# A change to a kernel

A Trainium2 kernel in raw Bass. Each change is traced through the code before it is run; then its result is given, and at the end why.

## The inputs

From the reference program:

~~~python
D_MODEL = 1024
BATCH = 1
SEQ = 1024
DEPTH = 1
DEC_BATCH = 1
DEC_SEQ = 64
PAST_LEN = 2048
CHUNK = 64
HEAD_DIM = 64
N_HEADS_A = 8
N_IDX_HEADS = 8
IDX_DIM = 64
TOPK_MAX = 256
N_HEADS_B = 8
N_KV_B = 2
GROUP_B = N_HEADS_B // N_KV_B
WINDOW = 128
WINDOW_CHUNKS = WINDOW // CHUNK
NUM_BUCKETS = 32
MAX_DISTANCE = 1024
D_FF = 4 * D_MODEL
EPS = 1e-6
Q_BLOCK = 128
NEG_INF = -1e30
WIDTH_A = N_HEADS_A * HEAD_DIM
WIDTH_B = N_HEADS_B * HEAD_DIM
SPLITS = (WIDTH_A, HEAD_DIM, HEAD_DIM, N_IDX_HEADS * IDX_DIM, IDX_DIM, N_IDX_HEADS,
          WIDTH_B, N_KV_B * HEAD_DIM, N_KV_B * HEAD_DIM, D_MODEL, D_MODEL)
IN_COLS = sum(SPLITS)
kernel_name = 'hybrid_stream_dsa_swa_step'
_drawn_inputs = setup_inputs
def setup_inputs(seed: int = 0) -> dict:
    key = jax.random.key(seed)
    ks = jax.random.split(key, 24)
    f32 = jnp.float32
    def nrm(k, shape, s):
        return jax.random.normal(k, shape, f32) * s
    w_c = min(WINDOW, PAST_LEN)
    return {
        'x_prompt': nrm(ks[0], (BATCH, SEQ, D_MODEL), 1.0),
        'x_sample': nrm(ks[1], (DEC_BATCH, DEC_SEQ, D_MODEL), 1.0),
        'cache_k_a': nrm(ks[2], (DEPTH, DEC_BATCH, PAST_LEN, HEAD_DIM), 1.0),
        'cache_v_a': nrm(ks[3], (DEPTH, DEC_BATCH, PAST_LEN, HEAD_DIM), 1.0),
        'cache_kidx': nrm(ks[4], (DEPTH, DEC_BATCH, PAST_LEN, IDX_DIM), 1.0),
        'cache_k_win': nrm(ks[5], (DEPTH, DEC_BATCH, w_c, N_KV_B, HEAD_DIM), 1.0),
        'cache_v_win': nrm(ks[6], (DEPTH, DEC_BATCH, w_c, N_KV_B, HEAD_DIM), 1.0),
        'c_prompt': nrm(ks[7], (BATCH, D_MODEL), 1.0),
        'c_sample': nrm(ks[8], (DEC_BATCH, D_MODEL), 1.0),
        'w_ada': nrm(ks[9], (DEPTH, D_MODEL, 6 * D_MODEL), 0.5 * D_MODEL ** -0.5),
        'b_ada': nrm(ks[10], (DEPTH, 6 * D_MODEL), 0.02),
        'g_norm1': 1.0 + nrm(ks[11], (DEPTH, D_MODEL), 0.05),
        'w_in': nrm(ks[12], (DEPTH, D_MODEL, IN_COLS), D_MODEL ** -0.5),
        'w_oa': nrm(ks[13], (DEPTH, WIDTH_A, D_MODEL), WIDTH_A ** -0.5),
        'w_ob': nrm(ks[14], (DEPTH, WIDTH_B, D_MODEL), WIDTH_B ** -0.5),
        'w_out': nrm(ks[15], (DEPTH, D_MODEL, D_MODEL), D_MODEL ** -0.5),
        'sinks': nrm(ks[16], (DEPTH, N_HEADS_B), 1.0),
        'rel_table': nrm(ks[17], (NUM_BUCKETS, N_HEADS_A + N_HEADS_B), 0.5),
        'g_norm2': 1.0 + nrm(ks[18], (DEPTH, D_MODEL), 0.05),
        'w_up': nrm(ks[19], (DEPTH, D_MODEL, D_FF), D_MODEL ** -0.5),
        'w_down': nrm(ks[20], (DEPTH, D_FF, D_MODEL), D_FF ** -0.5),
        'g_final': 1.0 + nrm(ks[21], (D_MODEL,), 0.05),
    }
def setup_inputs(seed=0):
    import zlib
    import numpy as np
    out = dict(_drawn_inputs(seed))
    spreads = {}
    factors = {'cache_k_a': 3.769,
     'cache_v_a': 3.176,
     'cache_kidx': 3.468,
     'sinks': 22.651,
     'rel_table': 4.677}
    for name, (base, spread) in spreads.items():
        noise = np.random.default_rng([zlib.crc32(name.encode()), seed]).standard_normal(out[name].shape)
        drawn = base * np.exp(spread * noise) if base else spread * noise
        out[name] = jnp.asarray(drawn.astype(out[name].dtype))
    for name, factor in factors.items():
        out[name] = (out[name] * factor).astype(out[name].dtype)
    return out
~~~

## The kernel

This version passes the check below. Parts that the changes do not touch are left out, as marked.

~~~python
from contextlib import ExitStack, contextmanager
import concourse.bass as bass
from concourse import mybir
F32 = mybir.dt.float32
F32R = mybir.dt.float32r
I32 = mybir.dt.int32
ALU = mybir.AluOpType
ACT = mybir.ActivationFunctionType
AX = mybir.AxisListType.X
P = 128
DM = 1024
SEQ = 1024
# ... lines 13 to 15 left out
HD = 64
# ... lines 17 to 24 left out
TOK = SEQ + DEC
KT = DM // P
NT = 9
NBLK = SEQ // P
SKEYS = PAST + DEC
GROUPS = [(0, 364), (364, 362), (726, 362)]
ACTW = KT * TOK
# ... lines 32 to 34 left out
T_QA, T_KV, T_QI, T_KI, T_QB, T_KB, T_VB, T_GATE, NTILE = 0, 4, 5, 9, 10, 14, 15, 16, 32
# ... lines 36 to 42 left out
SEL_W = _o + SKEYS
# ... lines 44 to 48 left out
SEL_BITS = 32
# ... lines 50 to 77 left out
    units = []
# ... lines 79 to 110 left out
def hybrid_step(nc, x_prompt, x_sample, cache_k_a, cache_v_a, cache_kidx, cache_k_win, cache_v_win,
# ... lines 112 to 115 left out
    with ExitStack() as ctx:
        ARENA, ARENA_AT = 53200, 16512
        ctx.enter_context(nc.sbuf_tensor("arena", [P, ARENA], F32))
        def at(name, shape, dt, off):
            size = 1
            for s in shape[1:]:
                size *= s
            assert off + size <= ARENA, name
            return nc.alloc_sbuf_tensor_at(name, shape, dt, offset=ARENA_AT + 4 * off)
        A, B, C = 0, 2 * ACTW, 4 * ACTW
        W = 5 * ACTW
        S = W + 6 * 1024
# ... lines 128 to 131 left out
        def keep(name, shape, dt=F32):
            size = 1
            for s in shape[1:]:
                size *= s
            t = at(name, shape, dt, small[0])
            small[0] += -(-size // 8) * 8
            return t
# ... lines 139 to 144 left out
        modT = keep("modT", [P, 48, 2])
        gain1 = keep("gain1", [P, KT, 2])
        gain2 = keep("gain2", [P, KT, 2])
# ... lines 148 to 155 stand in the diff
        mid_sq = keep("mid_sq", [P, NT])
        mid_rstd = keep("mid_rstd", [P, NT])
        key_bits = keep("key_bits", [P, NSEL], I32)
# ... lines 159 to 174 left out
        rden = keep("rden", [P, 4, 2])
        sink_b = keep("sink_b", [P, 8])
        sink_pair = keep("sink_pair", [P, 4])
# ... lines 178 to 187 stand in the diff
        vec_rows = at("vec_rows", [80, P], F32, B + 14336)
        table_sb = at("table_sb", [NBUCKETS, 16], F32, B + 14464)
        onehot = at("onehot", [NBUCKETS, RELS], F32, B + 14480)
        bias_rows = at("bias_rows", [16, RELS], F32, A)
        mod_rows = at("mod_rows", [2, 2 * DM], F32, C)
        x_tok = [at(f"x_tok{s}", [P, DM], F32, x_at) for s, x_at in
                 enumerate((C + 6144, C + 7168, B + 8192, B + 9216, z_out_at, z_out_at + 1024))]
        h_hi = at("h_hi", [P, KT, TOK], F32R, A)
        h_lo = at("h_lo", [P, KT, TOK], F32R, A + ACTW)
        kI_hi = at("kI_hi", [P, TOK], F32R, B)
        kI_lo = at("kI_lo", [P, TOK], F32R, B + 1088)
        kIS_hi = at("kIS_hi", [P, PAST], F32R, B + 2176)
        kIS_lo = at("kIS_lo", [P, PAST], F32R, B + 4224)
# ... lines 201 to 226 left out
        probT = [at(f"probT{s}", [P, 4 * P], F32, A + 15168 + 512 * s) for s in range(2)]
        y_tok = [at(f"y_tok{s}", [P, NT, P], F32, (A + 16192, W + 2112, A + 1152)[s]) for s in range(3)]
        y_hi = [at(f"y{b}_hi", [P, 4, TOK], F32R, B + ACTW * n) for n, b in enumerate("AB")]
        y_lo = [at(f"y{b}_lo", [P, 4, TOK], F32R, B + ACTW * n + 4352) for n, b in enumerate("AB")]
        kAS_hi = at("kAS_hi", [P, PAST], F32R, B + ACTW)
        kAS_lo = at("kAS_lo", [P, PAST], F32R, B + ACTW + 2048)
        biasS = at("biasS", [P, SKEYS], F32, B + ACTW + 4096)
        tok_raw = [at(f"tok_raw{m}", [P, TOK], F32, (B + 7424, A + 9728, A + 10816)[m]) for m in range(3)]
        kA_raw = at("kA_raw", [P, TOK], F32, B + 6336)
        cacheA = at("cacheA", [P, 16, 2, HD], F32, B + 12416)
        kb_tok = at("kb_tok", [P, NT, P], F32, B + 4288)
        kB_hi = at("kB_hi", [P, 2, TOK], F32R, C)
        kB_lo = at("kB_lo", [P, 2, TOK], F32R, C + 2176)
# ... lines 240 to 245 stand in the diff
        kB_raw = at("kB_raw", [P, 2, TOK], F32, B + 15232)
        m_hi = at("m_hi", [P, KT, TOK], F32R, A)
        m_lo = at("m_lo", [P, KT, TOK], F32R, A + ACTW)
        gate = [at(f"gate{s}", [P, 2, TOK], F32, C + 2 * TOK * s) for s in range(2)]
        mixA = [at(f"mixA{s}", [P, 364], F32, C + 4352 + 368 * s) for s in range(2)]
        mixB = [at(f"mixB{s}", [P, 364], F32, C + 5088 + 368 * s) for s in range(2)]
        mixS = [at(f"mixS{s}", [P, 364], F32, C + 5824 + 368 * s) for s in range(2)]
        xT = at("xT", [P, KT, TOK], F32, C)
        h2_hi = at("h2_hi", [P, KT, TOK], F32R, B)
        h2_lo = at("h2_lo", [P, KT, TOK], F32R, B + ACTW)
        sq_sum = at("sq_sum", [P, TOK], F32, B + ACTW + 5 * TOK)
        sq_tmp = at("sq_tmp", [P, 2, TOK], F32, B + ACTW + 6 * TOK)
# ... lines 258 to 269 left out
        psum = ctx.enter_context(nc.psum_tensor("psum", [P, 8, 512], F32))
        psum_w = psum[:, :, :].rearrange("p b c -> p (b c)")
        def bank(b, n=512, rows=slice(0, P)):
            return psum_w[rows, 512 * b:512 * b + n]
        zT = nc.dram_tensor("zT_scratch", (NTILE * P, TOK), F32, kind="Internal")
# ... lines 275 to 277 left out
        def sem(name):
            if name not in names:
                names[name] = ctx.enter_context(nc.semaphore(name))
            return names[name]
        block = ctx.enter_context(nc.Block())
        units = attention_units()
# ... lines 284 to 286 left out
        NA = starts[4]
# ... lines 288 to 336 left out
        def q_groups(n):
            grp = pieces[n][0]
            last = TOK if grp == NSEL - 1 else P * (SEL_BLOCKS[grp] + 1)
            return 3 * (n // PER_PAIR) + next(g + 1 for g, (c0, w) in enumerate(GROUPS) if last <= c0 + w)
# ... lines 341 to 348 stand in the diff
            spans = [(a - c0, e - c0, (SEQ - Q0) * odd + a - Q0)]
            if c0 + n > SEQ:
                spans.append((SEQ - c0, n, 2 * (SEQ - Q0) + DEC * odd))
# ... lines 352 to 357 left out
        def _(sp):
            jobs = Count()
            raw_in = sem("raw_in0"), sem("raw_in1")
            def twice(dst, make_src, signal):
                for half in range(2):
# ... lines 363 to 370 stand in the diff
                sp.dma_start(vec_rows[r0:r0 + n, :], bass.AP(src.tensor, 0, [[P, n], [1, P]])).then_inc(sem("vec_in"), 16)
            sp.dma_start(sink_b[:, :], bass.AP(sinks.tensor, 0, [[0, P], [1, 8]])).then_inc(sem("sink_in"), 16)
            def load_ada(n, slot):
                sp.dma_start(ada_w[slot][:, :, :],
                             bass.AP(w_ada.tensor, n * 512, [[6 * DM, P], [P * 6 * DM, KT], [1, 512]]))\
# ... lines 376 to 386 left out
            for n in range(4):
                load_x(n)
                if n >= 2:
                    sp.wait_ge(sem("ada_used"), n - 1)
# ... lines 391 to 399 left out
            def cols(w, width, col, k=KT):
                return bass.AP(w.tensor, col, [[width, P], [P * width, k], [1, 1024 // k]])
# ... lines 402 to 404 left out
            def project(t0, trips):
                with loop(sp, trips, {jobs: 2}) as i:
                    for u in range(2):
# ... lines 408 to 420 stand in the diff
            load_tile(T_QI, 1)
            for t in range(2, NT):
# ... lines 423 to 425 left out
            load_tile(IDX_TILES[0], 0)
            sp.wait_ge(sem("h_lo_done"), NT)
            for half in range(2):
                sp.dma_start(cacheI[:, :, half, :], cache_kidx[0, 0].rearrange("(t p) d -> p t d", p=P))\
                    .then_inc(sem("cacheI_in"), 16)
            load_tile(IDX_TILES[1], 1)
            load_tile(IDX_TILES[2], 0)
            stored = sem("out_stored")
# ... lines 434 to 437 left out
            load_tile(IDX_TILES[3], 1)
            project(0, 2)
            project(10, 3)
            def load_tok(m):
                t = (T_KV, T_KB, T_VB)[m]
                sp.dma_start(tok_raw[m][:, :], bass.AP(zT, t * P * TOK, [[TOK, P], [1, TOK]])).then_inc(sem(f"tok_in{m}"), 16)
            sp.wait_ge(sem("thresh_ready"), 1)
# ... lines 445 to 462 stand in the diff
                sp.wait_ge(sem(f"z_stored{slot}"), 16 * 15)
            for m in range(1, 3):
                load_tok(m)
            sp.dma_start(cacheV[:, :, :], cache_v_a[0, 0].rearrange("(t p) d -> p t d", p=P)).then_inc(sem("cacheV_in"), 16)
            def load_q(hh):
                if hh:
                    sp.wait_ge(sem("q_split"), hh)
                row = T_QA * P + hh * HD if hh < 8 else T_QB * P + (hh - 8) * HD
                twice(lambda r: q_raw[r, :], lambda half: bass.AP(zT, row * TOK, [[TOK, HD], [1, TOK]]), sem("q_in"))
            def load_bias(pair):
                for half in range(2):
                    hh = 2 * pair + half
                    if pair:
                        sp.wait_ge(sem("biased"), starts[pair - 1] + (8, 12)[half])
                    sp.dma_start(biasA[half][:, :], bass.AP(relF, hh * RELS + REL0 - (SEQ - P) - (P - 1), [[1, P], [1, SEQ]]))\
                        .then_inc(sem(f"biasA_in{half}"), 16)
# ... lines 479 to 497 left out
            for pair in range(1, 5):
                load_q(2 * pair)
                load_q(2 * pair + 1)
# ... lines 501 to 503 left out
            for half in range(2):
                r = slice(64 * half, 64 * half + 64)
                sp.dma_start(kwin_d[:, :, half, :], cache_k_win[0, 0]).then_inc(sem("kwin_in"), 16)
                sp.dma_start(kB_raw[r, :, :], bass.AP(zT, T_KB * P * TOK, [[TOK, HD], [HD * TOK, 2], [1, TOK]]))\
                    .then_inc(sem("kB_in"), 16)
            sp.dma_start(vwin[:, :], wide(cache_v_win)).then_inc(sem("vwin_in"), 16)
            sp.wait_ge(sem("y_done"), NA)
            for half in range(2):
# ... lines 512 to 519 stand in the diff
                           for m, w in enumerate((w_oa, w_ob))])
            def load_gates(i, u):
                for g in range(2):
# ... lines 523 to 532 stand in the diff
            load_gates(0, 1)
            mixed = Count(6)
            with loop(sp, 3, {jobs: 2, mixed: 6}) as i:
                for u in range(2):
                    load_mix_w(i + 1, u)
                    sp.wait_ge(sem("mixed"), mixed.n + (3 * u + 3))
                    load_gates(i + 1, u)
            def load_out(i, u):
                load_w(u, [(tiles(u), cols(w_out, DM, i * (2 * P) + P * u))])
# ... lines 542 to 544 left out
            sp.dma_start(xT[:, :, :], bass.AP(xTd, 0, [[TOK, P], [P * TOK, KT], [1, TOK]])).then_inc(sem("xT_in"), 16)
# ... lines 546 to 555 left out
            sp.dma_start(g_fin[:, :], bass.AP(g_final.tensor, 0, [[0, P], [1, DM]])).then_inc(sem("gfin_in"), 16)
# ... lines 557 to 562 left out
            sp.wait_ge(sem("out_stored"), 16 * 12)
        @block.gpsimd
        def _(pl):
# ... lines 566 to 568 left out
            pl.sem_inc(sem("w_split"), 2)
            def split(slot, dmas=1):
                j = jobs.next()
                pl.wait_ge(sem(f"raw_in{slot}"), raw_in[slot].next(16 * dmas))
                pl.wait_ge(sem("w_used"), j)
                pl.sem_inc(sem("split_begun"), 1)
                pl.tensor_copy(w_hi[slot][:, :], w_raw[slot][:, :]).then_inc(sem("w_hi_made"), 1)
                pl.wait_ge(sem("w_hi_made"), hi_made.next())
                pl.tensor_tensor(w_lo[slot][:, :], w_raw[slot][:, :], w_hi[slot][:, :].bitcast(F32),
                                 ALU.subtract).then_inc(sem("w_split"), 1)
            def splits(trips, body, dmas=1):
                per = {jobs: body, hi_made: body, raw_in[0]: 8 * body * dmas, raw_in[1]: 8 * body * dmas}
                with loop(pl, trips, per):
                    for u in range(body):
                        split(u % 2, dmas)
            split(0)
            for t in range(NT):
                n = P if t < NBLK else DEC
                pl.wait_ge(sem("h_hi_done"), t + 1)
                pl.tensor_tensor(h_lo[:, :, t * P:t * P + n], h_f[t % 2][:, :, 0:n],
                                 h_hi[:, :, t * P:t * P + n].bitcast(F32), ALU.subtract).then_inc(sem("h_lo_done"), 1)
            for n in range(1, 6):
# ... lines 591 to 610 stand in the diff
                pl.tensor_tensor(q[64:P, :], q_raw[64:P, ::-1], q[64:P, :].bitcast(F32), ALU.subtract)\
                    .then_inc(sem("q_split"), 1)
                pl.wait_ge(sem("q_split"), hh + 1)
                if hh % 2 == 1:
                    pair = hh // 2
                    if pair >= 2:
                        pl.wait_ge(sem("piece_made"), through(starts[pair - 1]))
                    for half in range(2):
                        pl.tensor_copy(q_pair[pair_slot(pair)][:, 64 * half:64 * half + 64],
                                       q_hl[q_slot(hh - 1 + half)][:, 0:DEC].bitcast(F32)).then_inc(sem("q_pair_done"), 1)
                    pl.wait_ge(sem("q_pair_done"), hh + 1)
            splits(4, 2, dmas=2)
            splits(4, 2)
            split(0)
            for k in range(1, KT, 2):
                pl.wait_ge(sem("h2_hi_done"), k + 1)
# ... lines 627 to 632 left out
        def _(pe):
            uses = Count()
            jobs = Count()
            def group_product(slot, kt, wk, wc, a_hi, a_lo, ak, c0, n, b, first=False, ready=None):
# ... lines 637 to 639 left out
                for m, (k, a) in enumerate(zip(wk, ak)):
                    if ready:
                        ready(a)
                    for p, (w, x) in enumerate(((whi, a_hi), (whi, a_lo), (wlo, a_hi))):
                        ins = pe.matmul(bank(b, n), w[:, k, wc], x[:, a, c0:c0 + n],
                                        start=(m == 0 and p == 0), stop=(m == len(wk) - 1 and p == 2))
                    if first and m == 0:
                        pe.wait_ge(sem("acc_full"), uses.n)
                        pe.sem_inc(sem("w_used"), 1)
                ins.then_inc(sem("acc_full"), 1)
# ... lines 650 to 664 stand in the diff
            n_rel = RELS // 5
            for m in range(5):
                ins = pe.matmul(bank(m, n_rel, slice(0, 16)), table_sb[:, :], onehot[:, n_rel * m:n_rel * (m + 1)],
                                start=True, stop=True)
            ins.then_inc(sem("rel_made"), 1)
            pe.wait_ge(sem("ident_in"), 16)
            pe.wait_ge(sem("vec_in"), 16 * 5)
            pe.transpose(bank(7, 80), vec_rows[:, :], ident[0:80, 0:80]).then_inc(sem("vec_turned"), 1)
            pe.wait_ge(sem("silu_done"), 1)
            def ada(n, in_count, slot):
# ... lines 675 to 679 left out
                ins.then_inc(sem("ada_used"), 1)
# ... lines 681 to 693 left out
            def turn_mod(c0, n, out_count):
# ... lines 695 to 698 left out
                ins.then_inc(sem("mod_turned"), 1)
# ... lines 700 to 712 left out
            pe.wait_ge(sem("mod_done"), 1)
            def turn_cache(raw, m, signal):
                for k in range(8):
# ... lines 716 to 728 stand in the diff
            project_tile(1)
            pe.wait_ge(sem("kIS_lo_done"), 1)
            turn_cache(cacheI, 1, "cacheI_turned")
# ... lines 732 to 737 left out
            def beside_step(pr, step):
                g, k = divmod(step, KT)
# ... lines 740 to 751 left out
                if k == 0 and g == 0:
                    pe.wait_ge(sem("acc_full"), uses.n)
                    pe.sem_inc(sem("w_used"), 1)
# ... lines 755 to 760 left out
            for n, (grp, h, _, c0, w) in enumerate(pieces):
# ... lines 762 to 770 left out
                for cc in range(0, w, 512):
                    wc = min(512, w - cc)
                    out = bank(2 * (n % 2) + cc // 512, wc)
                    for p in range(2):
                        if grp < NSEL - 1:
                            keys = (kI_hi, kI_lo)[p][:, cc:cc + wc]
                        elif c0 + cc < PAST:
# ... lines 778 to 782 left out
                for step in range(steps_done(pr, m - 1), steps_done(pr, m)):
                    beside_step(pr, step)
            pe.wait_ge(sem("relu_done"), NPIECE)
# ... lines 786 to 819 stand in the diff
                    pe.wait_ge(sem("kAS_lo_done"), 1)
                turn_cache(cacheA, m, "cacheA_turned")
# ... lines 822 to 833 left out
            def logits(u):
# ... lines 835 to 838 left out
                else:
                    q0 = TOK - P - P * u["blk"]
                    hh = [8 * (u["br"] == "b") + h for h in u["heads"]]
                    pe.wait_ge(sem("q_split"), hh[-1] + 1)
# ... lines 843 to 887 left out
            def turn_probs(u, g, tiles):
# ... lines 889 to 894 left out
                ins.then_inc(sem(f"turned{s}"), 1)
            def weigh(u, g, before, tiles):
# ... lines 897 to 899 left out
                for m, (lane, kb) in enumerate(tiles):
# ... lines 901 to 904 left out
            def turn_outputs(pair, part):
                pe.wait_ge(sem("y_done"), starts[pair + 1])
                for g, tl in units[starts[pair + 1] - 1]["turn"][part:part + 1]:
                    s, k = g % 2, g // 2
                    pe.wait_ge(sem(f"turn_read{s}"), k)
                    for m, t in enumerate(tl):
                        n = P if t < NBLK else DEC
                        ins = pe.transpose(bank(4 + s)[:, m * P:m * P + n], y_tok[pair_slot(pair)][0:n, t, :], ident[0:n, 0:n])
                    ins.then_inc(sem(f"turned{s}"), 1)
            def weigh_all(u):
                groups = u["groups"]
                if u["n"] >= 2:
                    pe.wait_ge(sem("y_done"), u["n"] - 1)
                for k, (g, before, tiles) in enumerate(groups):
# ... lines 919 to 924 stand in the diff
                n = u["n"]
                pe.wait_ge(sem("probs_made"), n + 1)
                for g, _, tiles in u["groups"][:2]:
# ... lines 928 to 933 stand in the diff
                    weigh_all(u)
                for pair, part in turned_after(n):
                    turn_outputs(pair, part)
                if n + 1 == NA:
                    pe.wait_ge(sem("kwin_in"), 32)
                    pe.wait_ge(sem("piece_biased"), through(NA))
# ... lines 940 to 1007 left out
        def _(ac):
            zs = Count()
# ... lines 1010 to 1018 left out
            ac.activation(sig_c[:, :], vecT[:, 64:80], ACT.Sigmoid).then_inc(sem("sig_done"), 1)
            ac.wait_ge(sem("swap_in"), 16)
            ac.activation(swap_r[:, :], swap[:, :], ACT.Copy, scale=-NEG_R).then_inc(sem("swap_r_done"), 1)
            ac.sem_inc(sem("ada_out"), 1)
            ac.sem_inc(sem("bank_free"), NBANK)
            for s in range(2):
                ac.sem_inc(sem(f"z_stored{s}"), (32, 16)[s])
            def ada_out(n, slot):
                ac.wait_ge(sem("ada_used"), n + 1)
                ac.activation(mod_rows[:, bass.ds(n * 512, 512)] if not isinstance(n, int) else mod_rows[:, n * 512:n * 512 + 512],
                              bank(6 + slot, 512, slice(0, 2)), ACT.Copy).then_inc(sem("ada_out"), 1)
            def x_stats(t):
# ... lines 1031 to 1039 left out
                ac.activation(xT_out[t % 2][:, :, 0:n], bank(0, 1024).rearrange("p (k c) -> p k c", k=KT)[:, :, 0:n],
                              ACT.Copy).then_inc(sem("xT_staged"), 1)
# ... lines 1042 to 1045 left out
            for t in range(NT):
                n = P if t < NBLK else DEC
                ac.wait_ge(sem("h_f_done"), t + 1)
                ac.activation(h_hi[:, :, t * P:t * P + n], h_f[t % 2][:, :, 0:n], ACT.Copy).then_inc(sem("h_hi_done"), 1)
# ... lines 1050 to 1052 left out
            def z_tile(u, before, dst, select=False):
                ac.wait_ge(sem(f"z_stored{u}"), before)
                for g, (c0, n) in enumerate(GROUPS):
                    ac.wait_ge(sem("acc_full"), uses.next() + 1)
                    ac.activation(z_out[:, u, c0:c0 + n], bank(3 * u + g, n), ACT.Copy).then_inc(sem("bank_free"), 1)
                    if select and g != 1:
                        count_signs()
                ac.wait_ge(sem("bank_free"), uses.n + NBANK)
                ac.dma_start(dst, z_out[:, u, :]).then_inc(sem(f"z_stored{u}"), 16)
            def z_evacuate(t0, trips, select=False):
                with loop(ac, trips, {zs: 2, uses: 6, passes: 4 * select}) as i:
                    for u in range(2):
                        z_tile(u, zs.n * 8 + 16,
                               bass.AP(zT, i * (2 * P * TOK) + (t0 + u) * P * TOK, [[TOK, P], [1, TOK]]), select)
            def count_signs():
# ... lines 1068 to 1072 left out
                ins.then_inc(sem("signs_counted"), 1)
            def keys_hi(dst, src, read, value, signal):
                ac.wait_ge(sem(read), value)
                ac.activation(dst, src, ACT.Copy, scale=HD ** -0.5).then_inc(sem(signal), 1)
            for g, (c0, n) in enumerate(GROUPS):
# ... lines 1078 to 1081 left out
                ac.activation(z_out[0:HD + 8, 0, c], bank(g, n, slice(0, HD + 8)), ACT.Copy).then_inc(sem("kI_hi_done"), 1)
# ... lines 1083 to 1095 left out
            def beside_out(pr, g):
# ... lines 1097 to 1101 left out
                ac.activation(z_out[:, 1, c0:c0 + n], bank(4 + g, n), ACT.Copy).then_inc(sem("bank_free"), 1)
            for n, (grp, h, _, c0, w) in enumerate(pieces):
# ... lines 1104 to 1109 left out
                if n == LAST_SAMPLE + 2:
                    ac.wait_ge(sem("weighed"), LAST_SAMPLE + 1)
                    ac.activation(half_sum[0:DEC, :], score[DEC:P, SEL_SAMPLE:SEL_W], ACT.Copy).then_inc(sem("half_copied"), 1)
            for pr, g in beside_at.get(NPIECE, []):
                beside_out(pr, g)
            ac.wait_ge(sem("bank_free"), uses.n + NBANK)
            ac.dma_start(bass.AP(zT, T_KV * P * TOK, [[TOK, P], [1, TOK]]), z_out[:, 1, :]).then_inc(sem("z_stored1"), 16)
# ... lines 1117 to 1131 stand in the diff
            for m in range(2):
                keys_hi(kAS_hi[:, 1024 * m:1024 * m + 1024], bank(6, 1024), "cacheA_turned", m + 1, "kAS_hi_done")
            ac.activation(selmask[DEC:P, SEL_SAMPLE:SEL_W], selmask[0:DEC, SEL_SAMPLE:SEL_W].bitcast(F32), ACT.Copy)\
                .then_inc(sem("mask_ready"), 1)
            ac.wait_ge(sem("tok_done"), 3)
            def q_hi(hh):
                ac.wait_ge(sem("q_in"), 32 * (hh + 1))
                if hh >= 4:
                    ac.wait_ge(sem("q_pair_done"), 2 * (hh // 2 - 1))
                    ac.wait_ge(sem("piece_made"), through(starts[hh // 2 - 1]))
                ac.activation(q_hl[q_slot(hh)][:, :], q_raw[:, ::-1], ACT.Copy).then_inc(sem("q_hi"), 1)
# ... lines 1143 to 1154 left out
            def copy_turned(g, before, n):
# ... lines 1156 to 1160 left out
                ac.activation(probT[1][:, 0:n], bank(5, n), ACT.Copy).then_inc(sem("turn_read1"), 1)
            def turn_hi(pair, part):
                br, m = divmod(pair, 4)
                if pair == 0 and part == 0:
                    ac.wait_ge(sem("out_stored"), 16 * 12)
                for g, tl in units[starts[pair + 1] - 1]["turn"][part:part + 1]:
                    c0, n = tl[0] * P, min(4 * P, TOK - tl[0] * P)
                    ac.wait_ge(sem(f"turned{g % 2}"), g // 2 + 1)
                    ac.activation(blocks(y_hi[br][:, m, c0:c0 + n], n), forward(bank(4 + g % 2, n), n), ACT.Copy).then_inc(sem("turn_hi"), 1)
# ... lines 1170 to 1217 left out
            for k in range(KT):
# ... lines 1219 to 1226 left out
                ac.activation(h2_hi[:, k, :], h2_f[:, k % 2, :], ACT.Copy).then_inc(sem("h2_hi_done"), 1)
            us = Count()
            with loop(ac, 8, {us: 12}):
                for d in range(4):
                    for g, (c0, n) in enumerate(GROUPS):
# ... lines 1232 to 1235 left out
                        ac.activation(u_hi[:, d, c0:c0 + n], u_sq[:, s, 0:n], ACT.Copy).then_inc(sem("u_hi_done"), 1)
# ... lines 1237 to 1249 left out
        def _(dv):
            chain = Count()
            uses = Count()
            def link(ins):
                ins.then_inc(sem("dve_step"), 1)
                dv.wait_ge(sem("dve_step"), chain.next())
            dv.wait_ge(sem("vec_turned"), 1)
            dv.tensor_copy(vecT[:, :], bank(7, 80)).then_inc(sem("vec_done"), 1)
# ... lines 1258 to 1267 stand in the diff
            dv.tensor_scalar(nsink_b[:, :], sink_b[:, :], -1.0, None, ALU.mult)
            link(dv.tensor_scalar(nsink_pair[:, :], sink_pair[:, :], -1.0, None, ALU.mult))
# ... lines 1270 to 1278 stand in the diff
                for s in range(2):
                    ins = dv.scalar_tensor_tensor(dst[:, :, s], modT[:, 8 * part:8 * part + 8, s], 1.0,
                                                  vecT[:, norm:norm + 8], ALU.add, ALU.mult)
                    link(ins)
            def normalise_x(t):
                n = P if t < NBLK else DEC
                dv.wait_ge(sem("x_squared"), t + 1)
                dv.tensor_scalar(row_sq[0:n, t:t + 1], row_sq[0:n, t:t + 1], 1.0 / DM, EPS, ALU.mult, ALU.add)\
# ... lines 1287 to 1290 left out
                x = x_tok[t % XRING][0:n, :]
                dv.tensor_scalar(x, x, row_rstd[0:n, t:t + 1], None, ALU.mult).then_inc(sem("x_normed"), 1)
            for t in range(AHEAD):
                normalise_x(t)
            dv.wait_ge(sem("mod_turned"), 1)
            mod_out(0, 16, 6)
            gain(gain1, 1, 48)
            dv.sem_inc(sem("mod_done"), 1)
            for t in range(NT):
                n = P if t < NBLK else DEC
                s = int(t == NBLK)
                dv.wait_ge(sem("xn_turned"), t + 1)
                if t >= 2:
                    dv.wait_ge(sem("h_lo_done"), t - 1)
                for k in range(KT):
                    ins = dv.tensor_scalar(h_f[t % 2][:, k, 0:n], bank(2 + 2 * (t % 2), 1024)[:, k * P:k * P + n],
                                           gain1[:, k, s:s + 1], modT[:, k, s:s + 1], ALU.mult, ALU.add)
# ... lines 1308 to 1310 left out
            def keys_lo(dst, src, hi, made, value, signal):
                dv.wait_ge(sem(made), value)
                dv.scalar_tensor_tensor(dst, src, HD ** -0.5, hi.bitcast(F32), ALU.mult, ALU.subtract).then_inc(sem(signal), 1)
# ... lines 1314 to 1321 left out
            def q_idx_lo(pair, g, b):
# ... lines 1323 to 1330 left out
                dv.sem_inc(sem("bank_free"), 1)
# ... lines 1332 to 1343 left out
            dv.sem_inc(sem("kidx_done"), 1)
            for n, (grp, h, col, c0, w) in enumerate(pieces):
# ... lines 1346 to 1354 left out
                else:
                    dv.wait_ge(sem("weighed"), last_same(n) + 1)
                    dv.scalar_tensor_tensor(out, relu_d[n % 2][:, 0:w], wt, out, ALU.mult, ALU.add).then_inc(sem("weighed"), 1)
# ... lines 1358 to 1374 left out
            with loop(dv, SEL_BITS, {chain: 5, passes: 1}):
# ... lines 1376 to 1382 left out
                dv.wait_ge(sem("signs_counted"), passes.n)
# ... lines 1384 to 1414 left out
            for g in range(NSEL):
# ... lines 1416 to 1420 left out
                link(dv.tensor_scalar(over[r, 0:w], score[r, c], th, None, ALU.is_gt, ALU.add, accum_out=count[r, g:g + 1]))
                link(dv.tensor_scalar(need[r, g:g + 1], count[r, g:g + 1], -1.0, float(TOPK), ALU.mult, ALU.add))
                link(dv.tensor_scalar(tie[r, 0:w], score[r, c], th, None, ALU.is_equal))
                link(dv.tensor_tensor_scan(rank[r, 0:w], tie[r, 0:w], tie[r, 0:w], 0.0, ALU.add, ALU.max))
# ... lines 1425 to 1434 stand in the diff
                keys_lo(kAS_lo[:, c], bank(6, 1024), kAS_hi[:, c], "kAS_hi_done", m + 1, "kAS_lo_done")
            for m, dst in enumerate((kv_tok, kb_tok, vb_tok)):
                dv.wait_ge(sem("tok_turned"), m + 1)
# ... lines 1438 to 1440 left out
            def denominator(u):
                s, L = ring(u), slice(0, u["lanes"])
                dv.wait_ge(sem("probs_made"), u["n"] + 1)
                if u["br"] == "b":
                    dv.tensor_tensor(den[:, s, L], rsum[:, s, L], esink[:, s, L], ALU.add).then_inc(sem("den_made"), 1)
            def inverse(u):
                s, L = ring(u), slice(0, u["lanes"])
                if u["br"] == "b":
                    dv.wait_ge(sem("den_made"), u["n"] - NA + 1)
                total = den if u["br"] == "b" else rsum
                dv.reciprocal(rden[:, s, L], total[:, s, L]).then_inc(sem("inverse_made"), 1)
            def biased(u, between=None):
                s, n = ring(u), u["n"]
                if n >= 3:
                    g = units[n - 3 if u["br"] == "a" else max(n - 4, NA - 1)]["groups"][-1][0]
                    dv.wait_ge(sem(f"turned{g % 2}"), g // 2 + 1)
                if u["blk"] is None and n >= starts[1]:
                    m = [p["n"] for p in units if p["blk"] is None and p["n"] < n][-1]
                    for g, _, _ in units[m]["groups"][-2:]:
                        dv.wait_ge(sem(f"turned{g % 2}"), g // 2 + 1)
# ... lines 1461 to 1501 left out
                    dv.wait_ge(sem("probT_used0"), before)
                dv.tensor_copy(probT[0][:, 0:n], bank(4, n)).then_inc(sem("turn_read0"), 1)
            def turn_lo(pair, part):
                br, m = divmod(pair, 4)
                for g, tl in units[starts[pair + 1] - 1]["turn"][part:part + 1]:
                    c0, n = tl[0] * P, min(4 * P, TOK - tl[0] * P)
                    dv.wait_ge(sem("turn_hi"), 3 * pair + part + 1)
                    dv.tensor_tensor(blocks(y_lo[br][:, m, c0:c0 + n], n), forward(bank(4 + g % 2, n), n),
                                     blocks(y_hi[br][:, m, c0:c0 + n].bitcast(F32), n), ALU.subtract).then_inc(sem(f"turn_read{g % 2}"), 1)
            def normalised(u):
# ... lines 1512 to 1515 left out
                g, before, _ = u["groups"][-1]
# ... lines 1517 to 1529 left out
                ins.then_inc(sem("y_done"), 1)
            biased(units[0])
            biased(units[1])
            for u in units:
# ... lines 1534 to 1547 left out
                if n + 1 == NA:
# ... lines 1549 to 1554 left out
                    biased(units[n + 1])
                    biased(units[n + 2])
                    biased(units[n + 3])
# ... lines 1558 to 1563 stand in the diff
            with loop(dv, 4, {uses: 12, mixes: 6, gates: 2}) as i:
                for u in range(2):
                    dv.wait_ge(sem("gates_ready"), gates.next())
                    for g, (c0, n) in enumerate(GROUPS):
# ... lines 1568 to 1582 left out
            def add_scaled(m, part, g, b):
                c0, n = GROUPS[g]
                spans = [(c0, n, 0)] if c0 + n <= SEQ else [(c0, SEQ - c0, 0), (SEQ, c0 + n - SEQ, 1)]
                for a, w, s in spans:
# ... lines 1587 to 1591 left out
                    ps = bank(b, n)[:, a - c0:a - c0 + w]
# ... lines 1593 to 1596 left out
            with loop(dv, 4, {uses: 6, squares: 2}) as i:
                for u in range(2):
# ... lines 1599 to 1603 left out
                    dv.tensor_tensor(sq_sum[:, :], sq_sum[:, :], sq_tmp[:, u, :], ALU.add).then_inc(sem("sq_added"), 1)
            link(dv.memset(ones[:, :], 1.0))
            dv.sem_inc(sem("ones_ready"), 1)
            dv.wait_ge(sem("sq_summed"), 1)
            dv.tensor_scalar(mid_sq[:, 0:NBLK], bank(4, NBLK), 1.0 / DM, EPS, ALU.mult, ALU.add)
            dv.tensor_scalar(mid_sq[0:DEC, NBLK:NT], bank(4, NT, slice(0, DEC))[:, NBLK:NT], 1.0 / DM, EPS,
                             ALU.mult, ALU.add).then_inc(sem("sq_mean"), 1)
# ... lines 1611 to 1626 left out
            with loop(dv, 8, {uses: 36, relus: 12}):
                for d in range(4):
                    for g, (c0, n) in enumerate(GROUPS):
# ... lines 1630 to 1634 left out
                        dv.sem_inc(sem("bank_free"), 1)
                        dv.wait_ge(sem("u_hi_done"), relus.next())
                        dv.tensor_tensor(u_lo[:, d, c0:c0 + n], u_sq[:, s, 0:n], u_hi[:, d, c0:c0 + n].bitcast(F32),
                                         ALU.subtract).then_inc(sem("u_done"), 1)
# ... lines 1639 to 1681 left out
~~~

## The check

Each version is built for the chip and then run in the instruction-level simulator with its race detector on. The run must end, and the outputs must be finite and agree with the reference within bounds. A version can fail by a data race, a semaphore race, a deadlock, NaN or inf, wrong values, a read of memory that it has not written, or a refusal by the build. The simulator fills memory that was never written with NaN and refuses most reads of bytes that still belong to an earlier tile.

## Change 1, to the kernel above

~~~diff
--- before.py
+++ after.py
@@ -148,8 +148,6 @@
         vecT = keep("vecT", [P, 80])
         sig_c = keep("sig_c", [P, 16])
         siluT = keep("siluT", [P, 16])
-        silu_hl = keep("silu_hl", [P, KT, 4], F32R)
-        pair_sum = keep("pair_sum", [4, 2])
         w_tok = keep("w_tok", [P, NT, 8])
         row_sq = keep("row_sq", [P, NT])
         row_rstd = keep("row_rstd", [P, NT])
@@ -178,10 +176,6 @@
         nsink_b = keep("nsink_b", [P, 8])
         nsink_pair = keep("nsink_pair", [P, 4])
         ada_w = [at(f"ada_w{s}", [P, KT, 512], F32, B + 4096 * s) for s in range(2)]
-        ada_raw = [at(f"ada_raw{s}", [P, 1024], F32, C + SEL_W + 1024 * s) for s in range(2)]
-        ada_hi = at("ada_hi", [P, 1024], F32R, B + 14976)
-        ada_lo = at("ada_lo", [P, 1024], F32R, B + 16000)
-        ada_row = at("ada_row", [4, 512], F32, B + 9088)
         xT_out = [at(f"xT_out{s}", [P, KT, P], F32, B + 10240 + 1024 * s) for s in range(2)]
         h_f = [at(f"h_f{s}", [P, KT, P], F32, B + (12288, 14480)[s]) for s in range(2)]
         x_sq = at("x_sq", [P, DM], F32, B + 13312)
@@ -240,6 +234,7 @@
         kBS_hi = at("kBS_hi", [P, 2, P], F32R, C + 4352)
         kBS_lo = at("kBS_lo", [P, 2, P], F32R, C + 4608)
         biasB = at("biasB", [P, 8, 2 * P], F32, C + SEL_W)
+        ada_c = [at(f"ada_c{s}", [P, KT, P], F32, A + (2304, 12992, 14016)[s]) for s in range(3)]
         biasBS = at("biasBS", [P, 4, 3 * CHUNK], F32, A)
         vwin = at("vwin", [P, P], F32, C + SEL_W + 2048)
         kwin_d = at("kwin_d", [P, 2, 2, HD], F32, W + 5568)
@@ -341,8 +336,7 @@
         XRING = len(x_tok)
         AHEAD = 4
         IDX_TILES = [T_QI + 1, T_QI + 2, T_QI + 3, T_KV]
-        NGATE = NTILE - T_GATE
-        NADA = 2 * NGATE
+        NADA = 4 * DM // P
         def q_spans(g, odd):
             c0, n = GROUPS[g]
             a, e = max(c0, Q0), min(c0 + n, SEQ)
@@ -363,8 +357,6 @@
                     sp.dma_start(dst(slice(64 * half, 64 * half + 64)), make_src(half)).then_inc(signal, 16)
             sp.dma_start(ident[:, :], ident_in).then_inc(sem("ident_in"), 16)
             sp.dma_start(swap[:, :], swap_in).then_inc(sem("swap_in"), 16)
-            for half in range(2):
-                sp.dma_start(pair_sum[2 * half:2 * half + 2, :], ident_in[0:2, 0:2]).then_inc(sem("pair_sum_in"), 16)
             sp.dma_start(onehot[:, :], onehot_in).then_inc(sem("table_in"), 16)
             sp.dma_start(table_sb[:, :], rel_table).then_inc(sem("table_in"), 16)
             for src, r0, n in ((b_ada, 0, 48), (g_norm1, 48, 8), (g_norm2, 56, 8), (c_prompt, 64, 8), (c_sample, 72, 8)):
@@ -408,13 +400,6 @@
                         load_in(t0, u, i)
             def load_tile(t, slot):
                 load_in(t - slot, slot)
-            def load_ada_part(j):
-                if j >= 2:
-                    sp.wait_ge(sem("ada_split"), j - 1)
-                i, kk = divmod(j, 4)
-                sp.dma_start(ada_raw[j % 2][:, :].rearrange("p (k n) -> p k n", k=2),
-                             bass.AP(w_ada.tensor, 2 * kk * P * 6 * DM + 2 * DM + 512 * i,
-                                     [[6 * DM, P], [P * 6 * DM, 2], [1, 512]])).then_inc(sem(f"ada_raw_in{j % 2}"), 16)
             load_tile(T_KI, 0)
             for t in range(4, XRING):
                 load_x(t)
@@ -445,18 +430,11 @@
             sp.wait_ge(sem("z_stored1"), 32)
             load_tok(0)
             twice(lambda r: kA_raw[r, :], lambda half: bass.AP(zT, T_KV * P * TOK, [[TOK, HD], [1, TOK]]), sem("kA_in"))
-            load_tile(T_GATE, 0)
-            for q in range(NGATE):
-                load_ada_part(2 * q)
-                if q + 1 < NGATE:
-                    load_tile(T_GATE + q + 1, (q + 1) % 2)
-                if q == 12:
-                    sp.wait_ge(sem("signs_counted"), SEL_BITS)
-                    for half in range(2):
-                        sp.dma_start(cacheA[:, :, half, :], cache_k_a[0, 0].rearrange("(t p) d -> p t d", p=P))\
-                            .then_inc(sem("cacheA_in"), 16)
-                load_ada_part(2 * q + 1)
-            sp.wait_ge(sem("ada_split"), NADA)
+            project(T_GATE, 8)
+            sp.wait_ge(sem("signs_counted"), SEL_BITS)
+            for half in range(2):
+                sp.dma_start(cacheA[:, :, half, :], cache_k_a[0, 0].rearrange("(t p) d -> p t d", p=P))\
+                    .then_inc(sem("cacheA_in"), 16)
             sp.dma_start(biasB[:, :, :], bass.AP(relF, 8 * RELS + REL0 - P - (P - 1), [[1, P], [RELS, 8], [1, 2 * P]]))\
                 .then_inc(sem("biasB_in"), 16)
             for slot in range(2):
@@ -512,8 +490,12 @@
                 r = slice(64 * half, 64 * half + 64)
                 sp.dma_start(biasBS[r, :, :], bass.AP(relF, (8 + half) * RELS + REL0 - P - (DEC - 1),
                                                       [[1, DEC], [2 * RELS, 4], [1, 3 * CHUNK]])).then_inc(sem("biasBS_in"), 16)
-            for hh in range(10, 16):
-                load_q(hh)
+            def load_ada_chunk(j):
+                if j >= 3:
+                    sp.wait_ge(sem("ada_used"), 4 + j - 2)
+                sp.dma_start(ada_c[j % 3][:, :, :],
+                             bass.AP(w_ada.tensor, 2 * DM + P * j, [[6 * DM, P], [P * 6 * DM, KT], [1, P]]))\
+                    .then_inc(sem(f"ada_c_in{j % 3}"), 16)
             def load_mix_w(i, u):
                 load_w(u, [(tiles(u)[:, 4 * m:4 * m + 4, :],
                             bass.AP(w.tensor, i * (2 * P) + P * u, [[DM, P], [P * DM, 4], [1, P]]))
@@ -523,10 +505,17 @@
                     sp.dma_start(gate[u][:, g, :],
                                  bass.AP(zT, i * (2 * P * TOK) + (T_GATE + KT * g + u) * P * TOK, [[TOK, P], [1, TOK]]))\
                         .then_inc(sem(f"gate_in{u}"), 16)
-            for g, _ in units[NA - 1]["turn"]:
-                sp.wait_ge(sem(f"turned{g % 2}"), g // 2 + 1)
-            load_mix_w(0, 0)
-            load_mix_w(0, 1)
+            load_q(10)
+            q_after = {4: 11, 8: 12, 13: 13, 17: 14, 22: 15}
+            for j in range(NADA):
+                load_ada_chunk(j)
+                if j == 5:
+                    for g, _ in units[NA - 1]["turn"]:
+                        sp.wait_ge(sem(f"turned{g % 2}"), g // 2 + 1)
+                    load_mix_w(0, 0)
+                    load_mix_w(0, 1)
+                if j in q_after:
+                    load_q(q_after[j])
             sp.wait_ge(sem("turned0"), mix_free[0])
             sp.wait_ge(sem("turned1"), mix_free[1])
             load_gates(0, 0)
@@ -591,20 +580,7 @@
                 split(n % 2)
             splits(2, 2)
             splits(3, 2)
-            def split_ada(j):
-                pl.wait_ge(sem(f"ada_raw_in{j % 2}"), 16 * (j // 2 + 1))
-                if j:
-                    pl.wait_ge(sem("ada_job_done"), j)
-                pl.tensor_copy(ada_hi[:, :], ada_raw[j % 2][:, :]).then_inc(sem("ada_hi_made"), 1)
-                pl.wait_ge(sem("ada_hi_made"), j + 1)
-                pl.tensor_tensor(ada_lo[:, :], ada_raw[j % 2][:, :], ada_hi[:, :].bitcast(F32),
-                                 ALU.subtract).then_inc(sem("ada_split"), 1)
-            split(0)
-            for q in range(NGATE):
-                split_ada(2 * q)
-                if q + 1 < NGATE:
-                    split((q + 1) % 2)
-                split_ada(2 * q + 1)
+            splits(8, 2)
             for hh in range(16):
                 q = q_hl[q_slot(hh)]
                 pl.wait_ge(sem("q_hi"), hh + 1)
@@ -650,15 +626,12 @@
             def start_job():
                 pe.wait_ge(sem("w_split"), 2 + jobs.next())
             per = {jobs: 2, uses: 6}
-            def project(trips, after=None):
+            def project(trips):
                 with loop(pe, trips, dict(per)) as i:
                     for u in range(2):
                         start_job()
                         for g, (c0, n) in enumerate(GROUPS):
-                            pe.wait_ge(sem("h_lo_done"), -(-(c0 + n) // P))
                             group_product(u, KT, range(KT), slice(0, P), h_hi, h_lo, range(KT), c0, n, 3 * u + g, first=(g == 0))
-                        if after:
-                            after(i, u)
             pe.sem_inc(sem("w_used"), 1)
             pe.sem_inc(sem("acc_full"), 1)
             pe.wait_ge(sem("table_in"), 32)
@@ -716,13 +689,11 @@
                     ins = pe.transpose(bank(6, 1024)[:, k * P:k * P + P],
                                        raw[:, 8 * m + k, :, :].rearrange("p a d -> p (a d)"), ident[:, :])
                 ins.then_inc(sem(signal), 1)
-            def project_tile(u, between=None):
+            def project_tile(u):
                 start_job()
                 for g, (c0, n) in enumerate(GROUPS):
                     pe.wait_ge(sem("h_lo_done"), -(-(c0 + n) // P))
                     group_product(u, KT, range(KT), slice(0, P), h_hi, h_lo, range(KT), c0, n, 3 * u + g, first=(g == 0))
-                    if between:
-                        between(g)
             project_tile(0)
             pe.wait_ge(sem("cacheI_in"), 32)
             turn_cache(cacheI, 0, "cacheI_turned")
@@ -786,34 +757,7 @@
             pe.wait_ge(sem("bank_free"), uses.n + NBANK)
             project(2)
             project(3)
-            def ada_part(j):
-                i, kk = divmod(j, 4)
-                pe.wait_ge(sem("ada_split"), j + 1)
-                if kk == 0 and i:
-                    pe.wait_ge(sem("ada_copied"), i)
-                for k in range(2):
-                    for p, w in enumerate((ada_hi, ada_lo)):
-                        ins = pe.matmul(bank(6, 512, slice(0, 4)), silu_hl[:, 2 * kk + k, :], w[:, 512 * k:512 * k + 512],
-                                        start=(kk == 0 and k == 0 and p == 0), stop=(kk == 3 and k == 1 and p == 1))
-                ins.then_inc(sem("ada_job_done"), 1)
-            def turn_ada(i):
-                pe.wait_ge(sem("ada_copied"), i + 1)
-                for t in range(4):
-                    c = 8 * i + 2 * t
-                    ins = pe.matmul(bank(7)[:, c:c + 2], ada_row[:, t * P:t * P + P], pair_sum[:, :], start=True, stop=True)
-                ins.then_inc(sem("mod_turned"), 1)
-            def beside_gate(q, g):
-                if g == 0:
-                    ada_part(2 * q)
-                elif g == 2:
-                    ada_part(2 * q + 1)
-                elif q and q % 2 == 0:
-                    turn_ada(q // 2 - 1)
-            pe.wait_ge(sem("pair_sum_in"), 32)
-            for q in range(NGATE):
-                project_tile(q % 2, between=lambda g, q=q: beside_gate(q, g))
-            turn_ada(7)
-            pe.wait_ge(sem("mod_done"), 2)
+            project(8)
             pe.wait_ge(sem("cacheA_in"), 32)
             for m in range(2):
                 if m:
@@ -919,6 +863,12 @@
                     weigh(u, g, before, tiles)
                     if k + 2 < len(groups):
                         turn_probs(u, groups[k + 2][0], groups[k + 2][2])
+            def ada_chunk(j):
+                pe.wait_ge(sem(f"ada_c_in{j % 3}"), 16 * (j // 3 + 1))
+                for k in range(KT):
+                    ins = pe.matmul(bank(7)[:, 256 + 2 * j:258 + 2 * j], ada_c[j % 3][:, k, :], siluT[:, k::KT],
+                                    start=(k == 0), stop=(k == KT - 1))
+                ins.then_inc(sem("ada_used"), 1)
             logits(units[0])
             logits(units[1])
             for u in units:
@@ -928,6 +878,8 @@
                     turn_probs(u, g, tiles)
                 if ahead(n):
                     logits(ahead(n))
+                if 0 <= n - NA < NADA:
+                    ada_chunk(n - NA)
                 if n > NA:
                     weigh_all(units[n - 1])
                 if n < NA:
@@ -1117,15 +1069,9 @@
             zs.n = 2
             z_evacuate(0, 2, select=True)
             z_evacuate(10, 3, select=True)
-            def ada_copy(i):
-                ac.wait_ge(sem("ada_job_done"), 4 * i + 4)
-                ac.wait_ge(sem("mod_turned"), i + 1)
-                ac.activation(ada_row[:, :], bank(6, 512, slice(0, 4)), ACT.Copy).then_inc(sem("ada_copied"), 1)
-            for q in range(NGATE):
-                if q and q % 2 == 0:
-                    ada_copy(q // 2 - 1)
-                z_tile(q % 2, (zs.n + q - q % 2) * 8 + 16, bass.AP(zT, (T_GATE + q) * P * TOK, [[TOK, P], [1, TOK]]), q < 6)
-            ada_copy(7)
+            z_evacuate(16, 3, select=True)
+            z_evacuate(22, 5)
+            ac.wait_ge(sem("out_stored"), 32)
             ac.wait_ge(sem("out_stored"), 32)
             ac.wait_ge(sem("selected"), NSEL)
             keys_hi(kA_hi[:, :], kA_raw[:, :], "kA_in", 32, "kA_hi_done")
@@ -1258,10 +1204,6 @@
             dv.wait_ge(sem("sig_done"), 1)
             dv.wait_ge(sem("vec_done"), 1)
             dv.tensor_tensor(siluT[:, :], vecT[:, 64:80], sig_c[:, :], ALU.mult).then_inc(sem("silu_done"), 1)
-            dv.wait_ge(sem("silu_done"), 1)
-            by_k = siluT[:, :].rearrange("p (s k) -> p k s", s=2)
-            link(dv.tensor_copy(silu_hl[:, :, 0:2], by_k))
-            link(dv.tensor_tensor(silu_hl[:, :, 2:4], by_k, silu_hl[:, :, 0:2].bitcast(F32), ALU.subtract))
             dv.wait_ge(sem("sink_in"), 16)
             dv.tensor_copy(sink_pair[0:64, :], sink_b[0:64, 0::2])
             link(dv.tensor_copy(sink_pair[64:P, :], sink_b[64:P, 1::2]))
@@ -1270,9 +1212,9 @@
             dv.sem_inc(sem("sink_ready"), 1)
             link(dv.memset(diag_r[:, :].bitcast(F32), 0.0))
             link(dv.memset(diag_r[0:64, 64:P].bitcast(F32), -1.0))
-            def mod_out(c0, n, b):
+            def mod_out(c0, n, b, at=0):
                 for s in range(2):
-                    ins = dv.tensor_tensor(modT[:, c0:c0 + n, s], bank(b, 2 * n).rearrange("p (m s) -> p m s", s=2)[:, :, s],
+                    ins = dv.tensor_tensor(modT[:, c0:c0 + n, s], bank(b)[:, at:at + 2 * n].rearrange("p (m s) -> p m s", s=2)[:, :, s],
                                            vecT[:, c0:c0 + n], ALU.add)
                     link(ins)
             def gain(dst, part, norm):
@@ -1425,10 +1367,6 @@
                 link(dv.scalar_tensor_tensor(tie[r, 0:w], rank[r, 0:w], need[r, g:g + 1], tie[r, 0:w], ALU.is_le, ALU.mult))
                 dv.scalar_tensor_tensor(selmask[r, c], tie[r, 0:w], -1.0, over[r, 0:w], ALU.add, ALU.add)\
                     .then_inc(sem("selected"), 1)
-            dv.wait_ge(sem("mod_turned"), 9)
-            mod_out(16, 32, 7)
-            gain(gain2, 4, 56)
-            dv.sem_inc(sem("mod_done"), 1)
             keys_lo(kA_lo[:, :], kA_raw[:, :], kA_hi[:, :], "kA_hi_done", 1, "kA_lo_done")
             for m in range(2):
                 c = slice(1024 * m, 1024 * m + 1024)
@@ -1558,6 +1496,10 @@
             normalised(units[NU - 1])
             for part in range(3):
                 turn_lo(7, part)
+            dv.wait_ge(sem("ada_used"), 4 + NADA)
+            mod_out(16, 32, 7, 256)
+            gain(gain2, 4, 56)
+            dv.sem_inc(sem("mod_done"), 1)
             dv.sem_inc(sem("mixed"), 6)
             uses.n = 3 * 32
             mixes, gates = Count(), Count()
~~~

### Trace

1. Hunks, in order.
 - `silu_hl`, `pair_sum`, `ada_raw/hi/lo/row` are dropped. `ada_c[0..2]` is added at A+2304, A+12992 and A+14016, [P, 8, 128] each.
 - `NADA` becomes 4·1024/128 = 32.
 - SP: the pair_sum load and `load_ada_part` go. Gate loading becomes `project(T_GATE, 8)`, with cacheA after it. `load_ada_chunk` is added, and `load_q(11..15)` and the mix weights are interleaved with it.
 - Pool: `split_ada` goes and `splits(8, 2)` replaces the sixteen gate splits.
 - PE: `project` loses its `h_lo_done` wait. The ada work beside the gates goes, and `ada_chunk` enters the unit loop on bank 7, columns 256 up.
 - ACT: `ada_copy` goes and the gates are evacuated by two loops.
 - DVE: `silu_hl` goes, `mod_out` gains `at`, and the rest of mod (modT 16..47) moves after attention.

2. Gate job counts. Before, the pool split tile 0 and then 15 more, 16 in all. `splits(8, 2)` is also 16. Per trip each raw slot gains 8·2·1 = 16, one DMA. SP issues 8·2 = 16 loads with the same slot parity. The counts agree.

3. Removed `pe.wait_ge(sem("h_lo_done"), ...)` inside `project`. Does a product read h too soon? `project_tile(0)` still waits, for group 2, on -(-(726+362)//128) = 9, all NT tiles. It runs on PE before any `project`, and h_lo follows h_hi. That line closes it.

4. ACT counts. `z_evacuate(16, 3, select=True)` covers tiles 16 to 21, and `z_evacuate(22, 5)` covers 22 to 31. Sign passes: (2+3+3) trips × 2 tiles × 2 = 32 = `SEL_BITS`. The old code selected for q < 6, the same six tiles. The `z_stored` thresholds advance by 16 per trip, as `(zs.n + q - q % 2) * 8 + 16` did. The second `out_stored` wait is an identical non-consuming wait.

5. cacheA at B+12416..14464 still waits for `signs_counted` 32. It now comes after all gate loads. PE asks for it only after `project(8)`, and no gate job needs it, so no cycle forms. Dropping the `ada_split` wait before biasB loses only protection of ada_raw, which no longer exists.

6. The shape of the new matmul. `ada_c` holds w_ada rows 128k+p and columns 2048+128j+m. `siluT[:, k::KT]` selects columns k and k+8, the prompt and sample values of the same k. Output is [128, 2] in fp32. j = 0 writes columns 256:258 and j = 31 writes 318:320, inside bank 7. Both operands are F32. `mod_out(16, 32, 7, 256)` reads 64 columns as (m, s), m = 0..31, which maps to modT 16..47. Values agree, and no hi/lo split is needed.

7. Accumulation. Each chunk opens with `start=(k == 0)` and closes within eight consecutive matmuls. The Trainium skill's PSUM page says first_mm clears bits and not data, so chunk 1 does not destroy columns 256:258. The chunk stands before `weigh_all`, not inside it, so no weigh accumulation issued by that function is open across it.

8. Slot recycling. `ada_used` is 4 after the first mod columns (four 512-column jobs). Chunk j waits for 4+j-2. For j = 3 that is 5, reached when chunk 0 finishes; for j = 31 it is 33, chunk 28 finished. PE waits 16·(j//3+1) on a semaphore per slot: 16 for j = 0, 96 for j = 15, 176 for j = 31. Only one DMA per slot semaphore is in flight.

9. SBUF placement. biasBS occupies A..768, y_tok[2] occupies A+1152..2304, and ada_c0 begins exactly at 2304 and ends at 3328. ada_c1 and ada_c2 cover 12992..15040, below probT at 15168. tok_raw[1] and [2] end at 11904. The loads follow `y_done` NA, after branch a. h_hi and h_lo are finished. Lines 201 to 226 are left out, so further aliases cannot be excluded. m_hi and m_lo cover these bytes later, but DVE waits for `ada_used` 36 before releasing `mixed` by 6 and starting the mix.

10. Could the interleaved SP queue deadlock? Chunk 4's load needs ada_used 6, PE iteration NA+1; then q 11 is loaded. q 12 follows the load of 8, which needs chunk 5. q 13 follows 13, which needs chunk 10. q 14 follows 17, which needs chunk 14. q 15 follows 22, which needs chunk 19. If a branch-b pair has nine units and logits run about four ahead, pairs 5, 6 and 7 are wanted near iterations 5, 14 and 23. Each is loaded before PE must block on a later chunk. `q_hi(12)` asks for the pieces before starts[5], whose q 8 and 9 came earlier. No cycle appears.

11. At j = 5 SP also waits for the last branch-a output turns. Chunks 0..5 are already issued, so PE can advance through iteration NA+5 and perform turns due there. `turned_after` is left out; a turn due later than NA+5 would hang. The mix loads use empty raw slots, and the pool consumes them only after q 15, so two loads do not block later q loads by job count.

12. Are 32 chunks all executed? `0 <= n - NA < NADA` needs at least 32 branch-b units. Four pairs over eight blocks plus a sample unit would give 36. The unit builder is left out, but `q_after` up to 22 fits that.

13. Bank 7 against other engines. DVE or ACT may read an attention output in bank 7 while `ada_chunk` writes other columns. The PSUM page calls same bank and quadrant a collision even at disjoint columns. `weigh_all` waits for `y_done` only after the chunk, so that wait does not cover it. Chunks 0 to 2 are behind `y_done` NA through their loads. For later chunks, the bank of `weigh` and the waits in `turn_probs` and `logits` are left out, so the conflict stays open and is not shown.

14. The moved mod result. DVE waits for `ada_used` 36, then reads bank 7; PE's next products, those of the mix, use banks 0 to 5. `link` orders modT before gain2. Printed uses of modT parts 2 to 5 follow on DVE.

15. Weighing: counts, addresses, values and the queue order all close on printed lines. The riskiest new access is the chunk's write to bank 7 beside attention reads, with hidden ordering. Its data is protected by columns 256..319, and its final read by `dv.wait_ge(sem("ada_used"), 4 + NADA)`. A bank conflict is the main alternative, then a hang at j = 5. A pass is forecast, with moderate confidence.

Verdict before the run: it passes the check (chance of passing: 60 in 100).

### Result

The version failed with a data race.

~~~text
PsumBankConflict: PSUM bank conflict (core 0): DVE READ(psum) and the earlier PE WRITE(psum) both use PSUM bank 7, partitions 0-31, and nothing orders them: the earlier instruction is PE instruction #3946 and engine DVE is only synchronized with PE instructions through #3927.
Prior Instruction I-4493 :  PE Matmult out=[dt.float32@psum_set+3846:[[4096, 128], [1, 2]]] in=[dt.float32@siluT_65_set+6:[[16, 128], [8, 2]], dt.float32@ada_c0_181_set+768:[[1024, 128], [1, 128]]] start_tensor_calc=False stop_tensor_calc=False tile_size=(128, 128) tile_position=(0, 0) 
Current Instruction I-9701 : DVE TensorTensor wait:S[probT_used0]>=57 out=[dt.float32@y_tok0_160_set+128:[[1152, 128], [1, 128]]] in=[dt.float32@psum_set+3584:[[4096, 128], [1, 128]], dt.float32@rden_88_set+2:[[8, 128], [1, 2], [0, 64]]] op=AluOpType.mult  update:S[y_done]++1
~~~

## Trying a fix

Step 13 left this open. PE #3946 writes psum+3846, column 262: chunk 3. DVE I-9701 reads columns 0..127 of bank 7, synchronized only through PE #3927. `weigh_all` waits after the chunk; PE must wait for every weighed unit's `y_done`, count n - 1, before it.

~~~diff
--- before.py
+++ after.py
@@ -880,4 +880,5 @@
                     logits(ahead(n))
                 if 0 <= n - NA < NADA:
+                    pe.wait_ge(sem("y_done"), n - 1)
                     ada_chunk(n - NA)
                 if n > NA:
~~~

Before iteration n only units through n-2 have been weighed, so n - 1 counts cover every pending read; later reads follow a later weigh. The new wait is tighter than `weigh_all`'s and could deadlock if DVE needed later PE work, but the reported read needed PE only through #3927, before chunk 3. Left-out DVE order, other readers of bank 7, and a second fault after chunk 3 remain the risks. Chance of passing: 77 in 100.

The patched version passed the check.

The pass confirms the order, though not on a chip. At n = NA, "only units through n-2" is false: unit NA - 1 is weighed too, and the chunk loads behind `y_done` NA cover it. The patch cures the fault but over-orders: likely only alternate outputs lie in bank 7, yet from chunk 2 on `weigh_all` no longer starts before the previous unit is normalised. No other place needs mending.

## Why change 1 failed

The Trainium skill's PSUM page decides the case: a TensorE write and a VectorE read in one bank and quadrant collide even at disjoint columns. An overlap on a chip would raise an error and mostly give wrong read data. Before the change these products ran beside the gates, and `pe.wait_ge(sem("mod_done"), 2)` ended them before attention.

The trace in hindsight. Step 13 found the right place and the right rule but left the conflict open, and step 15 leaned on disjoint columns ("protected by columns 256..319"), which keep the bytes apart but do not separate the two engines in the bank. Step 13 also stopped at `y_done` NA for chunks 0 to 2, but chunk 2 follows the weighing of unit NA, which that count does not cover. In step 15, "all close on printed lines" is false too: steps 9 to 12 rest partly on left-out lines.

What was assumed is that some other wait might order the read. The message shows that none did, and the printed code suggests why. `pe.wait_ge(sem("y_done"), u["n"] - 1)` in `weigh_all` lets one output remain unread while the next is computed, which is what a pair of output banks needs. Turned tiles use `bank(4 + s)`, so banks 6 and 7 are the likely pair. If so, a chunk fixed in `bank(7)` before that wait can meet an unread output on alternate units. In the patched version the chunk waits for that output as well.

Step 14 covered only the read of the mod result in bank 7, not the reads during attention. The counts in steps 2, 4, 6 and 8 hold on recount.

To carry over. When small matmuls are slipped into spare columns of a PSUM bank that another engine reads or writes, order each one against that engine's accesses to the same bank and quadrant, earlier and later, or give it a bank that the other engine does not use meanwhile. Disjoint columns do not separate two engines in one bank and quadrant.
